# A change to a kernel

A Trainium2 kernel in raw Bass. Each change is traced through the code before it is run; then its result is given, and at the end why.

## The inputs

From the reference program:

~~~python
D_MODEL = 1024
BATCH = 1
SEQ = 512
DEPTH = 1
DEC_BATCH = 8
DEC_SEQ = 1
PAST_LEN = 2048
PAGE_SIZE = 128
HEAD_DIM = 64
GROUP_WIDTH = D_MODEL // 4
A_HEADS = GROUP_WIDTH // HEAD_DIM
NSA_HEADS = GROUP_WIDTH // HEAD_DIM
DSA_HEADS = GROUP_WIDTH // HEAD_DIM
CONV_CH = GROUP_WIDTH
RWKV_W_RANK = 32
RWKV_A_RANK = 32
RWKV_G_RANK = 64
RWKV_DECAY_SCALE = 0.606531
RWKV_GN_EPS = 64e-5
NSA_CMP_BLOCK = 32
NSA_CMP_HIDDEN = 128
NSA_SEL_BLOCK = 64
NSA_TOPN = 16
NSA_LOCAL_BLOCKS = 2
NSA_WINDOW = 512
DSA_TOPK = 256
IDX_HEADS = 4
IDX_DIM = 32
CONV_K = 3
N_EXPERTS = 32
TOP_K = 4
EXPERT_FF = D_MODEL
SWIGLU_LIMIT = 7.0
SWIGLU_ALPHA = 1.702
MOE_MAX_BLOCK = 256
Q_BLOCK = 128
DN_ALPHA = (2 * DEPTH) ** 0.25
DN_BETA = (8 * DEPTH) ** -0.25
NEG_INF = -1e30
FORCE_SCORE = 1e4
A_COLS = 3 * GROUP_WIDTH + RWKV_W_RANK + RWKV_A_RANK + RWKV_G_RANK
B_COLS = GROUP_WIDTH + 6 * HEAD_DIM + 3 * NSA_HEADS
D_COLS = 3 * CONV_CH
IN_COLS = A_COLS + B_COLS + C_COLS + D_COLS
~~~

The reference program's inputs, by name, type and shape:

~~~text
x_prompt: float32 [1, 512, 1024]
x_sample: float32 [8, 1, 1024]
state_rwkv: float32 [1, 8, 4, 64, 64]
state_rwkv_shift: float32 [1, 8, 896]
cache_nsa_cmp: float32 [1, 160, 128, 2, 64]
cache_nsa_slc: float32 [1, 160, 128, 2, 64]
state_nsa_win: float32 [1, 8, 512, 2, 64]
cache_dsa_kv: float32 [1, 160, 128, 2, 64]
cache_dsa_idx: float32 [1, 160, 128, 32]
state_conv: float32 [1, 8, 2, 256]
page_table: int32 [8, 16]
c_prompt: float32 [1, 1024]
c_sample: float32 [8, 1024]
w_ada: float32 [1, 1024, 6144]
b_ada: float32 [1, 6144]
w_in: float32 [1, 1024, 2864]
w_out: float32 [1, 1024, 1024]
ln1_g: float32 [1, 1024]
ln1_b: float32 [1, 1024]
ln2_g: float32 [1, 1024]
ln2_b: float32 [1, 1024]
rwkv_mu: float32 [1, 896]
rwkv_w0: float32 [1, 256]
rwkv_w2: float32 [1, 32, 256]
rwkv_a0: float32 [1, 256]
rwkv_a2: float32 [1, 32, 256]
rwkv_g2: float32 [1, 64, 256]
rwkv_kk: float32 [1, 4, 64]
rwkv_ka: float32 [1, 4, 64]
rwkv_rk: float32 [1, 4, 64]
rwkv_gn_g: float32 [1, 256]
rwkv_gn_b: float32 [1, 256]
nsa_pe: float32 [1, 32, 2, 64]
nsa_w1: float32 [1, 2, 2048, 128]
nsa_w2: float32 [1, 2, 128, 64]
conv_w: float32 [1, 3, 256]
moe_wr: float32 [1, 1024, 32]
moe_br: float32 [1, 32]
moe_wgu: float32 [1, 32, 1024, 2048]
moe_bgu: float32 [1, 32, 2048]
moe_wd: float32 [1, 32, 1024, 1024]
moe_bd: float32 [1, 32, 1024]
~~~

## The kernel

This version passes the check below. Parts that the changes do not touch are left out, as marked.

~~~python
from contextlib import ExitStack
import numpy as np
import concourse.bass as bass
from concourse import mybir
F32 = mybir.dt.float32
I32 = mybir.dt.int32
U32 = mybir.dt.uint32
ALU = mybir.AluOpType
ACT = mybir.ActivationFunctionType
AX = mybir.AxisListType
ds = bass.ds
D = 1024
KD = D // 128
SEQ, DEC = 512, 8
NTOK = SEQ + DEC
# ... lines 16 to 19 left out
E, TOPK, FF = 32, 4, 1024
# ... lines 21 to 39 left out
def build(nc, io):
    top = ExitStack()
    with top:
# ... lines 43 to 49 left out
        ps = top.enter_context(nc.psum_tensor("ps", [128, 8, 512], F32))
# ... lines 51 to 58 left out
        G["outbuf"] = nc.dram_tensor("outbuf", (MAX_CH * SLOTS, D), F32, kind="Internal").ap()
# ... lines 60 to 96 left out
        for name, shape, dt in (("slot_i", [128, NT + 1, TOPK], I32),
                                ("gateW", [128, NT + 1, TOPK], F32),
                                ("GT", [E, NTOK], F32),
                                ("tab", [1, 2, E + 1], I32),
                                ("rowtok", [128, MAX_CH + AHEAD], I32),
# ... lines 102 to 112 left out
    ps, ident, ones, xh, w_ring = G["ps"], G["ident"], G["ones"], G["xh"], G["w_ring"]
# ... lines 114 to 208 left out
    ps, ident, xh, w_ring, w_in = G["ps"], G["ident"], G["xh"], G["w_ring"], G["w_in"]
# ... lines 210 to 307 left out
    ps, ident, ones = G["ps"], G["ident"], G["ones"]
# ... lines 309 to 885 left out
def block_compress(nc, io, G, ctx, sem, sbt):
    ps, ident = G["ps"], G["ident"]
# ... lines 888 to 905 left out
    r_mm, r_ev, t_mm, h_mm, g_ok, o_mm = (sem(n) for n in ("r_mm", "r_ev", "ct_mm", "ch_mm", "cg_ok", "co_mm"))
    tv_ev, ta_ev, x_ev = sem("ct_ev_v"), sem("ct_ev_a"), sem("cx_ev")
    OUTS = (4, 5, 6, 7)
    with nc.Block() as block:
        @block.sync
        def _(sp):
# ... lines 912 to 918 left out
            for c in range(4):
                sp.wait_ge(r_ev, c + 1)
# ... lines 921 to 927 left out
            sp.wait_ge(r_ev, 5)
# ... lines 929 to 944 left out
        def _(v):
# ... lines 946 to 954 left out
            for c in range(4):
                v.wait_ge(r_mm, c + 1)
                v.tensor_copy(rowsV[:, c].rearrange("p t n -> p (t n)"), ps[:, c % 4, :]).then_inc(r_ev, 1)
# ... lines 958 to 965 left out
            v.sem_inc(r_ev, 1)
# ... lines 967 to 989 left out
        def _(act):
# ... lines 991 to 1005 left out
            act.wait_ge(r_ev, 5)
# ... lines 1007 to 1009 left out
        def _(pe):
# ... lines 1011 to 1023 left out
            pe.wait_ge(r_ev, 5)
# ... lines 1025 to 1066 left out
def block_prompt_attention(nc, io, G, ctx, sem, sbt):
    ps, ident = G["ps"], G["ident"]
# ... lines 1069 to 1107 left out
    with nc.Block() as block:
        @block.sync
        def _(sp):
            sp.wait_ge(zero_ok, 1)
            for r in range(NTOK * TOPK, MAX_CH * SLOTS, 128):
                n = min(128, MAX_CH * SLOTS - r)
                sp.dma_start(G["outbuf"][r:r + n], zero[0:n]).then_inc(zero_st, 16)
            sp.wait_ge(zero_st, 16 * -(-(MAX_CH * SLOTS - NTOK * TOPK) // 128))
# ... lines 1116 to 1335 left out
    ps, ident, ones, mixT = G["ps"], G["ident"], G["ones"], G["mixT"]
# ... lines 1337 to 1732 left out
SLOTS = 32
MAX_CH = (NTOK * TOPK + E * SLOTS) // SLOTS
# ... lines 1735 to 1739 left out
def block_out_router(nc, io, G, ctx, sem, sbt):
    ps, ident, ones, mixT = G["ps"], G["ident"], G["ones"], G["mixT"]
    vlink, alink, plink = G["vlink"], G["alink"], G["plink"]
    slot_i, gateW, GT, tab, rowtok, biasT = (G[n] for n in ("slot_i", "gateW", "GT", "tab", "rowtok", "biasT"))
# ... lines 1744 to 1783 left out
    HI = sbt(ctx, "HI", [128, TOPK, NR, MAX_CH])
# ... lines 1785 to 1789 left out
    with nc.Block() as block:
# ... lines 1791 to 1815 left out
        def _(pe):
# ... lines 1817 to 1865 left out
            for k in range(TOPK):
                for t in range(NR):
                    for c in range(BLK):
                        m = pe.matmul(ps[SLOTS * c:SLOTS * c + SLOTS, 4, 0:MAX_CH], LO[:, k, t], HI[:, k, t],
# ... lines 1870 to 1903 left out
        def _(v):
# ... lines 1905 to 1985 left out
            L(v.tensor_copy(tab[0:1, 0, 0:E + 1], firstc[0:1]))
            L(v.tensor_copy(tab[0:1, 1, 0:E], nch[0:1]))
            L(v.memset(tab[0:1, 1, E:E + 1], 1))
# ... lines 1989 to 2005 left out
            L(TT(kt(HI[:]), iot[:, 0:MAX_CH].unsqueeze(1).broadcast_to((128, TOPK * NR, MAX_CH)), pf(0, MAX_CH), ALU.is_equal))
            v.sem_inc(rv, 1)
            v.wait_ge(rp, 2)
            L(v.memset(rowtok[:, MAX_CH:MAX_CH + AHEAD], 0))
            L(v.tensor_scalar(rowtok[:, 0:MAX_CH], ps[:, 4, 0:MAX_CH], float(BLK), blkf[:, 0:1], ALU.mult, ALU.add))
NQ = 4
OFF = NQ - 1
def block_experts(nc, io, G, ctx, sem, sbt):
    ps, ident, tab, rowtok, biasT = (G[n] for n in ("ps", "ident", "tab", "rowtok", "biasT"))
# ... lines 2015 to 2023 left out
    orow = sbt(ctx, "orow", [128, 256])
# ... lines 2025 to 2030 left out
    v_own, d_mm, r_ev, r_st, act_go = (sem("m_" + n) for n in ("v_own", "d_mm", "r_ev", "r_st", "act_go"))
    rows4 = lambda r: r.rearrange("r (g c) -> g r c", g=BLK)
    with nc.Block() as block:
        @block.sync
        def _(sp):
            def weights(b, e, F=None):
# ... lines 2037 to 2044 left out
                for p in range(2):
                    if F is not None:
                        sp.wait_ge(d_mm, F * 2 + p)
# ... lines 2048 to 2051 left out
            with sp.Fori(0, E // 2 - 1) as i:
                for b in range(2):
                    weights(b, 2 * i + (2 + b), sp.value_load(tab[0:1, 0, ds(2 * i + (1 + b), 1)], min_val=1, max_val=MAX_CH))
        @block.gpsimd
        def _(pool):
            total = pool.value_load(tab[0:1, 0, E:E + 1], min_val=E, max_val=MAX_CH)
# ... lines 2058 to 2062 left out
            with pool.Fori(1, total + 1) as g:
# ... lines 2064 to 2069 left out
        def _(pe):
            def turn_tokens():
                for t in range(2):
                    m = pe.transpose(ps[:, 4, t * 128:(t + 1) * 128], xg[:, t * 128:(t + 1) * 128], ident[:])
                m.then_inc(x_t, 1)
            def gate_up(p, q, b, i, g):
                if p == 0:
                    pe.wait_ge(gu_in[b][q], 16 * i + 16)
                    pe.sem_inc(pe_go, 1)
                if q == 0:
                    pe.wait_ge(gu_ev, 2 * g + p + 1)
                    pe.sem_inc(pe_go, 1)
                for t in range(2):
                    for c in range(BLK):
                        f = (4 * p + c) * 128
                        m = pe.matmul(ps[32 * c:32 * c + 32, p, 0:256].rearrange("r (s n) -> r s n", s=2),
                                      xT[:, t, 32 * q:32 * q + 32], wgu[b][:, 2 * q + t, :, f:f + 128],
                                      start=(q == 0 and t == 0), stop=(q == NQ - 1 and t == 1))
                if q == NQ - 1:
                    m.then_inc(bank_mm, 1)
                elif p == 1:
                    m.then_inc(gu_mm, 1)
            def turn_hidden(p, g):
                pe.wait_ge(gu_ev, 2 * g + p + 3)
                pe.wait_ge(t_rd, 2 * g + p + 1)
                pe.sem_inc(pe_go, 1)
                for s in range(2):
                    m = pe.transpose(ps[:, 2 + p, s * 128:(s + 1) * 128], gs[:, p, s * 128:(s + 1) * 128], ident[:])
                m.then_inc(t_mm, 1)
            def down(p, b, i, g):
                pe.wait_ge(d_in[b][p], 16 * i + 16)
                pe.wait_ge(a_ok, 2 * g + p + 1)
                pe.sem_inc(pe_go, 1)
                for k in range(4 * p, 4 * p + 4):
                    for c in range(BLK):
                        m = pe.matmul(ps[32 * c:32 * c + 32, 6, 0:256], aT[:, k, :], wd[b][:, k, 256 * c:256 * c + 256],
                                      start=(k == 0), stop=(k == KD - 1))
                m.then_inc(d_mm, 1)
            def chunk(b, i, g):
                pe.wait_ge(x_ev, g + 1)
                for q in range(NQ):
                    gate_up(0, q, b, i, g)
                for q in range(NQ):
                    gate_up(1, q, b, i, g)
                    if q == 1:
                        turn_hidden(0, g)
                load_next(2 * i + b + 1)
                pe.wait_ge(x_in, 16 * g + 32)
                pe.sem_inc(pe_go, 1)
                turn_tokens()
                turn_hidden(1, g)
                pe.wait_ge(r_ev, g + 1)
                down(0, b, i, g)
                down(1, b, i, g)
            pe.sem_inc(gu_mm, OFF - 1)
            pe.sem_inc(d_mm, 1)
            pe.wait_ge(x_in, 16)
            turn_tokens()
            entry = [nc.alloc_registers(f"expert_{n}", engines=[pe.engine]) for n in ("first", "chunks")]
            def load_next(e):
                nc.regs_mov(entry[0], pe.value_load(tab[0:1, 0, ds(e, 1)], min_val=0, max_val=MAX_CH))
                nc.regs_mov(entry[1], pe.value_load(tab[0:1, 1, ds(e, 1)], min_val=1, max_val=MAX_N))
            nc.regs_mov(entry[0], 0)
            nc.regs_mov(entry[1], pe.value_load(tab[0:1, 1, 0:1], min_val=1, max_val=MAX_N))
            with pe.Fori(0, E // 2) as i:
                for b in range(2):
                    F0 = pe.snap(entry[0], min_val=0, max_val=MAX_CH - 1)
                    N = pe.snap(entry[1], min_val=1, max_val=MAX_N)
                    with pe.Fori(0, N) as j:
                        chunk(b, i, F0 + j)
        @block.scalar
        def _(act):
            def turned():
                nc.scalar.activation(xT[:].rearrange("p k t -> p (k t)"), ps[:, 4, 0:256], ACT.Copy).then_inc(x_ev, 1)
            def evacuate(p, g):
                act.wait_ge(bank_mm, 2 * g + p + 1)
                nc.scalar.activation(gs[:, p, :], ps[:, p, 0:256], ACT.Copy).then_inc(gu_ev, 1)
            def sigmoid(p, g):
                act.wait_ge(sg_in, 2 * g + p + 1)
                nc.scalar.activation(sg[:, p], hx[:, p, 0:4, :], ACT.Sigmoid, scale=1.702).then_inc(sg_ok, 1)
            def store(g):
# ... lines 2151 to 2157 stand in the diff
            turned()
            evacuate(0, 0)
            sigmoid(0, 0)
            evacuate(1, 0)
            act.wait_ge(x_t, 2)
            turned()
            sigmoid(1, 0)
            with act.Fori(1, total) as g:
                evacuate(0, g)
                store(g - 1)
                sigmoid(0, g)
                evacuate(1, g)
                act.wait_ge(x_t, g + 2)
# ... lines 2171 to 2183 stand in the diff
                b = biasT[:, ds(e, 1), 8 * p:8 * p + 8].rearrange("p a c -> p (a c)").unsqueeze(2).broadcast_to((128, 8, SLOTS))
                v.wait_ge(t_mm, q + 1)
                TT(h, ps[:, 2 + p, 0:256].rearrange("p (a n) -> p a n", a=8), b, ALU.add).then_inc(t_rd, 1)
                v.wait_ge(t_rd, q + 3)
                TS(h, h, 7.0, None, ALU.min).then_inc(sg_in, 1)
                v.wait_ge(sg_in, q + 1)
                TS(h[:, 4:8, :], h[:, 4:8, :], -7.0, 1.0, ALU.max, ALU.add).then_inc(v_own, 1)
                v.wait_ge(v_own, 2 * q + 1)
                TT(h[:, 4:8, :], h[:, 4:8, :], h[:, 0:4, :], ALU.mult).then_inc(v_own, 1)
# ... lines 2193 to 2208 stand in the diff
    x1 = sbt(ctx, "x1", [128, NR, D])
    rowsg = sbt(ctx, "rowsg", [128, NR, TOPK, D])
    g2P = sbt(ctx, "g2P", [128, D])
    g2S = sbt(ctx, "g2S", [DEC, D])
    ln2 = sbt(ctx, "ln2", [128, 2, D])
    bd = sbt(ctx, "bd", [E, D])
    st = sbt(ctx, "st9", [128, 2, 6])
    mv = sbt(ctx, "mv9", [128, 2])
    rstd = sbt(ctx, "rstd9", [128, 1])
    x_in9, c_in9, b_in9, y_mm, y_rd, var9, rs9, out_ok, out_st = (sem("f_" + n) for n in (
        "x_in", "c_in", "b_in", "y_mm", "y_rd", "var", "rs", "out_ok", "out_st"))
    g_in = [sem(f"f_g_in{s}") for s in range(NR)]
    order = [NT] + list(range(NT))
    def rows_of(t):
        return 128 if t < NT else DEC
    with nc.Block() as block:
        @block.sync
        def _(sp):
            sp.dma_start(bd[:], io["moe_bd"][0]).then_inc(b_in9, 16)
            sp.dma_start(x1[0:DEC, NT, :], G["x2_dram"][SEQ:NTOK]).then_inc(x_in9, 16)
            sp.dma_start(x1[:, 0:NT, :], G["x2_dram"][0:SEQ].rearrange("(t p) d -> p t d", p=128)).then_inc(x_in9, 16)
            md = G["mod_dram"]
            sp.dma_start(g2P[:], bass.AP(md.tensor, 5 * D, [[0, 128], [1, D]])).then_inc(c_in9, 16)
            sp.dma_start(g2S[:], md[1:9, 5 * D:6 * D]).then_inc(c_in9, 16)
            for i, n in enumerate(("ln2_g", "ln2_b")):
                sp.dma_start(ln2[:, i], bass.AP(io[n].tensor, 0, [[0, 128], [1, D]])).then_inc(c_in9, 16)
            for s, t in enumerate(order):
                sp.wait_ge(out_ok, s + 1)
                if t < NT:
                    sp.dma_start(io["out0"][0, t * 128:(t + 1) * 128], x1[:, t]).then_inc(out_st, 16)
                else:
                    sp.dma_start(io["out1"].rearrange("b s d -> (b s) d"), x1[0:DEC, t]).then_inc(out_st, 16)
            sp.wait_ge(out_st, 16 * NR)
        @block.gpsimd
        def _(pool):
            for s, t in enumerate(order):
                r = rows_of(t)
                for k in range(TOPK):
                    nc.gpsimd.indirect_dma_start(rowsg[0:r, s, k], None, G["outbuf"],
                                                 bass.IndirectOffsetOnAxis(ap=slot_i[0:r, t, k:k + 1], axis=0))\
                        .then_inc(g_in[s], 16)
        @block.tensor
        def _(pe):
            pe.wait_ge(b_in9, 16)
            for s, t in enumerate(order):
                r = rows_of(t)
                if s >= 2:
                    pe.wait_ge(y_rd, s - 1)
                for a in range(2):
                    m = pe.matmul(ps[0:r, 2 * (s % 2) + a, :], GT[:, t * 128:t * 128 + r], bd[:, a * 512:(a + 1) * 512],
                                  start=True, stop=True)
                m.then_inc(y_mm, 1)
        @block.scalar
        def _(act):
            for s, t in enumerate(order):
                act.wait_ge(var9, s + 1)
                act.activation(rstd[0:rows_of(t)], mv[0:rows_of(t), 1:2], ACT.Sqrt).then_inc(rs9, 1)
        @block.vector
        def _(v):
            L = lambda i: vlink(v, i)
            v.wait_ge(x_in9, 32)
            v.wait_ge(c_in9, 64)
            for s, t in enumerate(order):
                r = rows_of(t)
                x = x1[0:r, t]
                y = rowsg[0:r, s, 0]
                half2 = lambda z: z.rearrange("p (a n) -> p a n", a=2)
                v.wait_ge(y_mm, s + 1)
                v.wait_ge(g_in[s], 16 * TOPK)
                L(v.scalar_tensor_tensor(half2(y), half2(y), gateW[0:r, t, 0:1], ps[0:r, 2 * (s % 2):2 * (s % 2) + 2, :],
                                         ALU.mult, ALU.add))
                v.sem_inc(y_rd, 1)
                for k in range(1, TOPK):
                    L(v.scalar_tensor_tensor(y, rowsg[0:r, s, k], gateW[0:r, t, k:k + 1], y, ALU.mult, ALU.add))
                L(v.tensor_tensor(y, y, (g2P if t < NT else g2S)[0:r], ALU.mult))
                L(v.scalar_tensor_tensor(x, x, DN_ALPHA, y, ALU.mult, ALU.add))
                for i in range(2):
                    L(v.bn_stats(st[0:r, i], x[:, i * 512:(i + 1) * 512]))
                L(v.bn_aggr(mv[0:r], st[0:r].rearrange("p a b -> p (a b)")))
                L(v.tensor_scalar(mv[0:r, 1:2], mv[0:r, 1:2], 1e-5, None, ALU.add))
# ... lines 2289 to 2318 left out
~~~

## The check

Each version is built for the chip and then run in the instruction-level simulator with its race detector on. The run must end, and the outputs must be finite and agree with the reference within bounds. A version can fail by a data race, a semaphore race, a deadlock, NaN or inf, wrong values, a read of memory that it has not written, or a refusal by the build. The simulator fills memory that was never written with NaN and refuses most reads of bytes that still belong to an earlier tile.

## Change 1, to the kernel above

~~~diff
--- before.py
+++ after.py
@@ -2151,7 +2151,7 @@
                 act.wait_ge(r_ev, g + 2)
                 act.dma_start(rows4(G["outbuf"][ds(g * SLOTS, SLOTS), :]), orow[:]).then_inc(r_st, 16)
             act.sem_inc(gu_ev, 2)
-            act.sem_inc(r_st, 16)
+            act.sem_inc(r_st, 32)
             nc.scalar.preload_act_table(ACT.Sigmoid)
             total = act.value_load(tab[0:1, 0, E:E + 1], min_val=E, max_val=MAX_CH)
             act.wait_ge(x_t, 1)
@@ -2171,13 +2171,12 @@
                 turned()
                 sigmoid(1, g)
             store(total - 1)
-            act.wait_ge(r_st, 16 * total + 16)
+            act.wait_ge(r_st, 16 * total + 32)
             act.sem_inc(act_go, 1)
         @block.vector
         def _(v):
             TT, TS = v.tensor_tensor, v.tensor_scalar
             v.sem_inc(t_rd, 2)
-            v.sem_inc(r_ev, 1)
             def activate(p, e, g):
                 q = 2 * g + p
                 h = hx[:, p]
@@ -2193,16 +2192,19 @@
                 v.wait_ge(v_own, 2 * q + 2)
                 v.wait_ge(sg_ok, q + 1)
                 TT(aT[:, 4 * p:4 * p + 4, :], h[:, 4:8, :], sg[:, p], ALU.mult).then_inc(a_ok, 1)
+            def result(g):
+                v.wait_ge(d_mm, 2 * g + 1)
+                v.wait_ge(r_st, 16 * g + 16)
+                v.tensor_copy(orow[:], ps[:, 6, 0:256]).then_inc(r_ev, 1)
             with v.Fori(0, E) as e:
                 F0 = v.value_load(tab[0:1, 0, ds(e, 1)], min_val=0, max_val=MAX_CH - 1)
                 N = v.value_load(tab[0:1, 1, ds(e, 1)], min_val=1, max_val=MAX_N)
                 with v.Fori(0, N) as j:
                     g = F0 + j
                     activate(0, e, g)
+                    result(g)
                     activate(1, e, g)
-                    v.wait_ge(d_mm, 2 * g + 3)
-                    v.wait_ge(r_st, 16 * g + 16)
-                    v.tensor_copy(orow[:], ps[:, 6, 0:256]).then_inc(r_ev, 1)
+            result(v.value_load(tab[0:1, 0, E:E + 1], min_val=E, max_val=MAX_CH))
 def block_combine(nc, io, G, ctx, sem, sbt):
     ps, vlink = G["ps"], G["vlink"]
     slot_i, gateW, GT = G["slot_i"], G["gateW"], G["GT"]
~~~

### Trace

1. The diff, hunk by hunk.
 - Scalar prologue: `act.sem_inc(r_st, 16)` becomes `act.sem_inc(r_st, 32)`. Semaphore `r_st`.
 - Scalar tail: the last wait goes from `16 * total + 16` to `16 * total + 32`. Semaphore `r_st`.
 - Vector prologue: `v.sem_inc(r_ev, 1)` is removed. Semaphore `r_ev`.
 - Vector: new helper `result(g)` waits for `d_mm` at 2g+1 and `r_st` at 16g+16, then copies `ps[:, 6, 0:256]` to `orow` and increments `r_ev`.
 - Vector loop: the old copy after `activate(1, e, g)`, with waits `d_mm` 2g+3 and `r_st` 16g+16, is removed. `result(g)` now stands between `activate(0, e, g)` and `activate(1, e, g)`.
 - Vector tail: one `result(total)` after the loops, with `total` loaded from `tab[0:1, 0, E:E+1]`.

2. Which chunk does `result(g)` evacuate? PE primes `d_mm` with `pe.sem_inc(d_mm, 1)`, and each `down` adds 1. After chunk g-1 the value is 1 + 2g, so the wait for 2g+1 means that chunk g-1 is complete. At g=0 the wait for 1 is met by the priming. At g=1 it needs 3, both `down` calls of chunk 0. For `result(total)` it needs 2·total+1, the last chunk. The helper copies the previous chunk's sum, one chunk later than the removed code did.

3. Can PE overwrite bank 6 before the copy? `down(0, b, i, g)` is preceded by `pe.wait_ge(r_ev, g + 1)`. With the priming gone, `result(0)` brings `r_ev` to 1, `result(1)` to 2, and `result(g)` to g+1. `down(0, g)` therefore waits for the copy of chunk g-1. The increment is attached to the copy itself, which the Trainium skill gives as a completion signal. This ordering holds, and PE and Vector do not meet in bank 6.

4. Is `orow` safe from a store still reading it? `result(g)` writes chunk g-1, so the store of chunk g-2 must have landed. The semaphore starts at 32 and g-1 stores add 16 each: 32 + 16(g-1) = 16g+16, exactly the wait. At g=1 the wait of 32 is met by the priming, and `orow` holds only the throwaway copy. At g=2 it needs 48, which is one whole store. Only one store can be outstanding, so partial increments of two DMAs cannot fill the count. The tail wait, 16·total+32, equals the priming plus `total` stores. The counts agree.

5. What does `result(0)` read? It reads bank 6, columns 0 to 255, before this block's first `down`. The printed code declares one `ps` for the whole kernel, but the writing lines are left out. Its value never reaches DRAM: store(0) requires `r_ev` 2, so `result(1)` overwrites `orow` first. Whether all 128 partitions had been written earlier cannot be settled from the printed lines. A small doubt remains.

6. Does `store` still receive its count? Its wait is `act.wait_ge(r_ev, g + 2)`, so store(g-1) waits for g+1. `result(g)` supplies that value. The number fits the data: store(g-1) sends chunk g-1, which `result(g)` copied. What remains is where the two calls sit on their queues.

7. Scalar's order in the loop is unchanged:
 - `evacuate(0, g)`
 - `store(g - 1)`
 - `sigmoid(0, g)`
 - `evacuate(1, g)`, then the wait for `x_t`, `turned()` and `sigmoid(1, g)`.
 
 Vector's order is now `activate(0, e, g)`, `result(g)`, `activate(1, e, g)`. Inside `activate`, the final multiply follows `v.wait_ge(sg_ok, q + 1)` with q = 2g + p. Does `activate(0, g)` depend on something that Scalar does only after `store(g - 1)`?

8. Chunk 0 by hand. Scalar runs `turned()`, `evacuate(0, 0)`, `sigmoid(0, 0)`, `evacuate(1, 0)`, `turned()` and `sigmoid(1, 0)` without a store. Vector's `activate(0, 0)` needs `sg_ok` 1, given by `sigmoid(0, 0)`. `result(0)` passes with `d_mm` 1 and `r_st` 32, and `r_ev` becomes 1. `activate(1, 0)` needs `sg_ok` 2, given by `sigmoid(1, 0)`. PE sees `r_ev` 1 and runs both downs, so `d_mm` becomes 3. Chunk 0 finishes with `sg_ok` = 2 and `r_ev` = 1.

9. Chunk 1 by hand. Scalar enters `act.Fori(1, total)` with g=1; `total` has `min_val=E`, 32, so this trip exists. It performs `evacuate(0, 1)`, then `store(0)`, whose first line waits for `r_ev` ≥ 2. Vector enters `activate(0, e, 1)` with q=2. It adds the bias, clamps, and raises `sg_in` to 3, then does the linear half, and reaches `v.wait_ge(sg_ok, 3)`. The value is 2. The third increment comes from `sigmoid(0, 1)`, which is behind `store(0)` on Scalar. The second `r_ev` increment comes from `result(1)`, which is behind `activate(0, e, 1)` on Vector.

10. Could another line break the cycle? In the printed block only the copy in `result` now increments `r_ev`; the priming increment is removed. `sg_ok` is incremented only by `sigmoid`. The gpsimd body is partly left out, but the old counts (one priming plus one per copy) matched the waits exactly, which leaves no spare increment. `wait_ge` stops the issuing queue, and both queues are in order, so `sigmoid(0, 1)` cannot pass `store(0)`.

11. Was the cycle absent before? The copy of chunk 0 stood after `activate(1, e, 0)`, needing only `d_mm` 3 from PE. It raised `r_ev` from 1 to 2 before Vector entered `activate(0, e, 1)`, so `store(0)` was released independently of `sigmoid(0, 1)`. Moving the copy behind the next chunk's first activation, with the store left in front of its sigmoid, creates the dependency.

12. Weighing. The buffer and count checks of steps 2 to 4 close. The read in step 5 is an open but minor possibility. The cycle between `r_ev` ≥ 2 on Scalar and `sg_ok` ≥ 3 on Vector occurs on every schedule in the second chunk. The forecast is that the run stops there, with PE also stuck at its `r_ev` wait for 2.

Verdict before the run: it deadlocks (chance of passing: 2 in 100).

### Result

The version deadlocked.

~~~text
DeadlockException: Deadlock detected!
simulate(): machine quiescent with 6 timeline(s) still parked — deadlock:
  Core 0: ACT waits for DVE, DVE waits for ACT.
  The program has branches, so an instruction said to be still to come may never run.
  Core 0: ACT is stuck at I-8770 (FusedRegOps, just before kernel.py:2152): m_r_ev (Sem237) is 1 and must be >= 2. DVE I-8371 (TensorCopy, kernel.py:2198) adds 1 on each pass of its loop, and DVE is stuck in that loop at I-8364; 1 more instruction would add to it.
  Core 0: DVE is stuck at I-8364 (TensorTensor, kernel.py:2194): m_sg_ok (Sem233) is 2 and must be >= 3. ACT I-8262 (Activation, kernel.py:2149) would add 1, but comes 2 instructions after I-8770, where ACT is stuck; 1 more instruction would add to it.
  Core 0: SP is stuck at I-8736 (FusedRegOps, just before kernel.py:2048): m_d_mm (Sem236) is 3 and must be >= 4. PE I-7991 (Matmult, kernel.py:2105) adds 1 on each pass of its loop, and PE is stuck in that loop at I-7969; 3 more instructions would add to it.
  Core 0: PE is stuck at I-7969 (EventSemaphore, just before kernel.py:2097): m_gu_ev (Sem229) is 5 and must be >= 6. ACT I-8248 (Activation, kernel.py:2146) adds 1 on each pass of its loop, and ACT is stuck in that loop at I-8770; 1 more instruction would add to it.
  Core 0: PL is stuck at I-8747 (FusedRegOps, just before kernel.py:2065): m_x_t (Sem225) is 3 and must be >= 4. PE I-7964 (Matmult, kernel.py:2073) adds 1 on each pass of its loop, and PE is stuck in that loop at I-7969; 1 more instruction would add to it.
~~~

## Trying a fix

Step 9 found this fault. In chunk 1, ACT at line 2152 has `m_r_ev` 1 and needs 2, while DVE at line 2194 has `m_sg_ok` 2 and needs 3. The repair must issue `sigmoid(0, g)` ahead of `store(g - 1)`, keeping the moved copy.

~~~diff
--- before.py
+++ after.py
@@ -2165,6 +2165,6 @@
             with act.Fori(1, total) as g:
                 evacuate(0, g)
+                sigmoid(0, g)
                 store(g - 1)
-                sigmoid(0, g)
                 evacuate(1, g)
                 act.wait_ge(x_t, g + 2)
~~~

`sigmoid(0, g)` now frees `activate(0, e, g)`, so `result(g)` can raise `r_ev` to g+1 for `store(g - 1)`. That copy needs nothing from `evacuate(1, g)`, and no count moves. The new risk is `aT`, rewritten without the old `d_mm` wait, but `t_mm` at 2g+1 comes after the previous chunk's downs on PE. `r_ev` at 1 shows that `result(0)` already ran. Left-out lines leave a small doubt. Chance of passing: 91 in 100.

The patched version passed the check.

The pass confirms that the reordered loop ends with correct values in the simulator; the patched version was not run on a chip. The patch cures the cycle and keeps the moved copy, the new counts and the final `result(...)`. It gives up issuing `store(g - 1)` ahead of `sigmoid(0, g)`, and `evacuate(1, g)` still stands behind the store. The store after the loop has no later Scalar work that `result(total)` needs, so no other printed place needs mending.

## Why change 1 failed

The deciding rule comes from the code: `wait_ge` holds an in-order queue, so two engines stop for good when the increment that each one waits for stands behind the other's wait and nothing else gives it.

Before the change, the copy of chunk g-1 needed only PE and earlier Scalar work, and it came ahead of `activate(0, e, g)`. That placement protected `store(g - 1)`. A chip would hang too, since the Trainium skill's debugging page lists unsatisfiable semaphore waits as a cause of hangs. That is not run.

The trace in hindsight. The forecast before the run was right. Step 9 decided it, with steps 8 and 10 supplying the counts.

Step 12 is false in "with PE also stuck at its `r_ev` wait for 2". PE is stuck earlier, in `turn_hidden(1, 1)`, where `gu_ev` is 5 and 2·1+1+3 = 6 is required. The missing increment belongs to `evacuate(1, 1)`, which is also behind the store.

Step 5 left open whether bank 6 was fully written before `result(0)`, because the lines are left out. The failing run shows only that the copy completed, since `r_ev` is 1; that alone does not show what the bank held. The patched version keeps `result(0)` and passed the check, so this read is not a fault there. Step 10 rested partly on a gpsimd body left out. The message, which counts 1 more instruction that would add to `r_ev`, fits the final `result(...)` call.

To carry over. When an instruction that releases another engine's wait, as the copy does here, is moved behind further waits on its own queue, check whether any of them needs work which the other engine issues only after the wait that is to be released. Run the first loop trip that contains both waits by hand on both queues; here it is the second chunk, since the first has no store.
